# Two-layer hybrid transformer: windowed attention, gated linear attention, gates and MLP

A Trainium2 kernel in Tile, and a series of changes to it. Each change is traced through the code, then its result is given.

Each of the two layers normalises and modulates `x` into a high and low float32r pair `H`, then `mix` computes attention with a sink in the `at` pool and gated linear attention in the `gl` pool. `gla` gates the attention branch, `merge` gates the other and adds the two, `project_out` adds the residual, and `mlp` works in eight chunks of 512 hidden columns. Weights other than `w_mod` and `w_decay` pass through `unit`, which loads `raw` by DMA and splits it into `whi` and `wlo`; each such product is three float32r matmuls into a PSUM tile, read out by ScalarE or VectorE. Python generators (`branch`, `gate`, `mod_group`) place the matmuls of one phase between the steps of another. Slots are shared by tag in fixed pools, and a tile's first write waits until the readers of the tile that held its slot have finished.

## The inputs

The reference program's inputs, by name, type and shape:

~~~text
x: float32 [1, 512, 1024]
c: float32 [1, 1024]
ctx: float32 [1, 256, 1024]
c_ctx: float32 [1024]
w_mod: float32 [2, 1024, 6144]
b_mod: float32 [2, 6144]
g_norm1: float32 [2, 1024]
w_in: float32 [2, 1024, 6688]
q_gain: float32 [2, 64]
k_gain: float32 [2, 64]
sink: float32 [2, 16]
w_decay: float32 [2, 2, 16, 512]
b_decay: float32 [2, 2, 512]
gla_gain: float32 [2, 256]
w_branch_attn: float32 [2, 1024, 1024]
w_branch_gla: float32 [2, 1024, 1024]
w_out: float32 [2, 1024, 1024]
g_norm2: float32 [2, 1024]
w_ff1: float32 [2, 1024, 4096]
w_ff2: float32 [2, 4096, 1024]
~~~

## The kernel

This version passes the check below.

~~~python
import math
from contextlib import ExitStack
import numpy as np
import concourse.bass as bass
from concourse import mybir
F32 = mybir.dt.float32
F32R = mybir.dt.float32r
I32 = mybir.dt.int32
U32 = mybir.dt.uint32
ALU = mybir.AluOpType
ACTF = mybir.ActivationFunctionType
AX = mybir.AxisListType.X
PSUM = bass.MemoryType.PSUM
DRAM = bass.MemoryType.DRAM
D = 1024
KD = D // 128
SEQ = 512
CTX = 256
DEPTH = 2
HD = 64
NKV = 4
GH = 4
DV = 256
DFF = 4096
CH = 512
EPS = 1e-6
NEG = -1e30
O_Q, O_K, O_V, O_GQ, O_GK, O_GV, O_GR, O_GA, O_SA, O_SB = np.cumsum(
    [0, 1024, 256, 256, 512, 512, 1024, 1024, 32, 1024]).tolist()
TOK = SEQ + CTX
class Stream:
    def __init__(self, t, off, col):
        self.T, self.off, self.col = t, off, col
        self.tiles = list(range(off // 128, (off + t) // 128))
LAT = Stream(SEQ, 0, 0)
CTXS = Stream(CTX, SEQ, 1)
class Pair:
    def __init__(self, hi, lo):
        self.hi, self.lo = hi, lo
class Net:
    def __init__(self, tc, io, es):
        self.tc, self.nc, self.io = tc, tc.nc, io
        ent = es.enter_context
        self.cp = ent(tc.tile_pool(name="const", bufs=1))
        self.wp = ent(tc.tile_pool(name="w", bufs=4))
        self.tp = ent(tc.tile_pool(name="t2", bufs=6))
        self.yp = ent(tc.tile_pool(name="y", bufs=2))
        self.pp = ent(tc.tile_pool(name="ps", bufs=1, space=PSUM))
        self.dp = ent(tc.tile_pool(name="dr", bufs=1, space=DRAM))
        self.flip = 0
        self.bg = None
        self.beat = 0
    def tick(self, every=2):
        self.beat += 1
        if self.bg is not None and self.beat % every == 0:
            next(self.bg, None)
    def finish_bg(self):
        for _ in self.bg or ():
            pass
        self.bg = None
    def act(self, out, in_, func, **kw):
        return self.nc.scalar.activation(out=out, in_=in_, func=func, **kw)
    def sub(self, out, a, b, eng=None):
        (eng or self.nc.vector).tensor_tensor(out=out, in0=a, in1=b, op=ALU.subtract)
    def mul(self, out, a, b, eng=None):
        (eng or self.nc.vector).tensor_tensor(out=out, in0=a, in1=b, op=ALU.mult)
    def add(self, out, a, b, eng=None):
        (eng or self.nc.vector).tensor_tensor(out=out, in0=a, in1=b, op=ALU.add)
    def copy(self, out, in_, eng):
        if eng is self.nc.scalar:
            self.act(out, in_, ACTF.Copy)
        else:
            eng.tensor_copy(out=out, in_=in_)
    def either(self):
        self.flip ^= 1
        return self.nc.scalar if self.flip else self.nc.vector
    def wide(self, shape, dt, name):
        return self.yp.tile(shape, dt, name=name, tag="wide")
    def t2(self, shape, name, dt=F32):
        return self.tp.tile(shape, dt, name=name, tag="t2")
    def mm(self):
        return self.pp.tile([128, 512], F32, name="mm", tag="mm", bufs=3)
    def pt(self):
        return self.pp.tile([128, 512], F32, name="pt", tag="pt", bufs=3)
    def pair(self, pool, shape, name, bufs=1):
        t = pool.tile([128, 2, *shape], F32R, name=name, tag=name, bufs=bufs)
        return Pair(t[:, 0], t[:, 1])
    def split(self, dst, src, idx, lo_eng=None):
        h, l = dst.hi[idx], dst.lo[idx]
        self.act(h, src, ACTF.Copy)
        self.sub(l, src, h.bitcast(F32), lo_eng)
    def unit(self, loads, shape=(4, 256), lo_eng=None, part=None):
        raw = self.wp.tile([128, *shape], F32, name="raw", tag="raw", bufs=3)
        hi = self.wp.tile([128, *shape], F32R, name="whi", tag="whi")
        lo = self.wp.tile([128, *shape], F32R, name="wlo", tag="wlo")
        loads(raw)
        idx = (slice(None), slice(None), part or slice(None))
        self.act(hi[idx], raw[idx], ACTF.Copy)
        self.sub(lo[idx], raw[idx], hi[idx].bitcast(F32), lo_eng)
        return Pair(hi, lo)
    def panel(self, w, c0, rows=(0, D), lo_eng=None):
        us = []
        for r in range(rows[0], rows[1], 512):
            src = w[r:r + 512, c0:c0 + 256].rearrange("(k p) c -> p k c", p=128)
            us.append(self.unit(lambda t: self.nc.sync.dma_start(out=t, in_=src), lo_eng=lo_eng))
        return us
    def fm(self, ps, us, f, X, n, t0=0):
        nc = self.nc
        ks = [(u, k) for u in us for k in range(u.hi.shape[1])]
        for i, (u, k) in enumerate(ks):
            wh, wl = u.hi[:, k, f * 128:(f + 1) * 128], u.lo[:, k, f * 128:(f + 1) * 128]
            xh, xl = X.hi[:, i, t0:t0 + n], X.lo[:, i, t0:t0 + n]
            nc.tensor.matmul(ps[:, :n], lhsT=wh, rhs=xh, start=(i == 0), stop=False)
            nc.tensor.matmul(ps[:, :n], lhsT=wh, rhs=xl, start=False, stop=False)
            nc.tensor.matmul(ps[:, :n], lhsT=wl, rhs=xh, start=False, stop=(i == len(ks) - 1))
    def tm(self, ps, us, X, t):
        nc = self.nc
        sl = slice(t * 128, (t + 1) * 128)
        total = 4 * len(us)
        for i in range(total):
            u, k = us[i // 4], i % 4
            xh, xl = X.hi[:, i, sl], X.lo[:, i, sl]
            nc.tensor.matmul(ps, lhsT=xh, rhs=u.hi[:, k], start=(i == 0), stop=False)
            nc.tensor.matmul(ps, lhsT=xh, rhs=u.lo[:, k], start=False, stop=False)
            nc.tensor.matmul(ps, lhsT=xl, rhs=u.hi[:, k], start=False, stop=(i == total - 1))
    def setup(self):
        self.nc.scalar.preload_act_table_set("natural_log_exp_and_others")
        nc, cp, io = self.nc, self.cp, self.io
        self.ident = cp.tile([128, 128], F32, name="ident")
        nc.sync.dma_start(out=self.ident, in_=io["cst_ident"])
        self.ones = cp.tile([128, 128], F32, name="ones")
        nc.gpsimd.memset(self.ones, 1.0 / D)
        self.eps = cp.tile([128, 1], F32, name="eps")
        nc.gpsimd.memset(self.eps, EPS)
        self.one_row = cp.tile([1, 128], F32, name="one_row")
        nc.gpsimd.memset(self.one_row, 1.0)
        self.gd = self.dp.tile([128, 6, TOK], F32, name="gd")
        self.xd = self.dp.tile([128, KD, TOK], F32, name="xd")
        rows = self.t2([16, 128], "crows")
        nc.sync.dma_start(out=rows[0:8], in_=io["c"].rearrange("o (k p) -> (o k) p", p=128))
        nc.sync.dma_start(out=rows[8:16], in_=io["c_ctx"].rearrange("(k p) -> k p", p=128))
        ps = self.pt()
        nc.tensor.transpose(ps[:, 0:16], rows, self.ident[0:16, 0:16])
        ccol = cp.tile([128, 16], F32, name="ccol")
        self.copy(ccol, ps[:, 0:16], nc.vector)
        e = cp.tile([128, 16], F32, name="cexp")
        self.act(e, ccol, ACTF.Exp, scale=-1.0)
        nc.vector.tensor_scalar_add(e, e, 1.0)
        r = cp.tile([128, 16], F32, name="crec")
        nc.vector.reciprocal(out=r, in_=e)
        self.cs = cp.tile([128, KD, 2], F32, name="cs")
        self.mul(self.cs.rearrange("p k s -> p s k"), ccol.rearrange("p (s k) -> p s k", s=2),
                 r.rearrange("p (s k) -> p s k", s=2))
    def load_x(self, pool, x):
        nc, io = self.nc, self.io
        for st, src in ((CTXS, io["ctx"]), (LAT, io["x"])):
            for i, t in enumerate(st.tiles):
                xin = pool.tile([128, D], F32, name="xin", tag="xin", bufs=3)
                nc.sync.dma_start(out=xin, in_=src[0, i * 128:(i + 1) * 128, :])
                for h in range(2):
                    ps = self.pt()
                    for k in range(4):
                        kk = h * 4 + k
                        nc.tensor.transpose(ps[:, k * 128:(k + 1) * 128], xin[:, kk * 128:(kk + 1) * 128], self.ident)
                    self.copy(x[:, h * 4:h * 4 + 4, t * 128:(t + 1) * 128], ps.rearrange("p (k t) -> p k t", k=4),
                              self.either())
    def layer_small(self, l):
        nc, cp, io = self.nc, self.cp, self.io
        rows = self.t2([74, 128], "lrows")
        at = {}
        n = 0
        for nm, ap in (("b_mod", io["b_mod"][l]), ("g1", io["g_norm1"][l]), ("g2", io["g_norm2"][l]),
                       ("bd0", io["b_decay"][l, 0]), ("bd1", io["b_decay"][l, 1]), ("gg", io["gla_gain"][l])):
            k = ap.shape[0] // 128
            nc.sync.dma_start(out=rows[n:n + k], in_=ap.rearrange("(k p) -> k p", p=128))
            at[nm] = (n, n + k)
            n += k
        ps = self.pt()
        nc.tensor.transpose(ps[:, 0:74], rows, self.ident[0:74, 0:74])
        col = cp.tile([128, 74], F32, name="lcol", tag="lcol", bufs=2)
        self.copy(col, ps[:, 0:74], nc.vector)
        self.col = {nm: col[:, a:b] for nm, (a, b) in at.items()}
        self.mod = cp.tile([128, 6, KD, 2], F32, name="mod", tag="mod", bufs=2)
        self.A = {}
        row = self.t2([1, 144], "brow")
        nc.sync.dma_start(out=row[:, 0:64], in_=io["q_gain"][l:l + 1])
        nc.sync.dma_start(out=row[:, 64:128], in_=io["k_gain"][l:l + 1])
        nc.sync.dma_start(out=row[:, 128:144], in_=io["sink"][l:l + 1])
        ps = self.pt()
        nc.tensor.matmul(ps[:, 0:144], lhsT=self.one_row, rhs=row, start=True, stop=True)
        self.gains = cp.tile([128, 2, HD], F32, name="gains", tag="gains", bufs=2)
        self.act(self.gains[:, 0], ps[:, 0:64], ACTF.Copy, scale=HD ** -0.5)
        self.copy(self.gains[:, 1], ps[:, 64:128], nc.vector)
        self.sink = cp.tile([128, 16], F32, name="sink", tag="sink", bufs=2)
        self.copy(self.sink, ps[:, 128:144], nc.vector)
        self.nsink = cp.tile([128, 16], F32, name="nsink", tag="nsink", bufs=2)
        nc.vector.tensor_scalar_mul(self.nsink, self.sink, -1.0)
    def mod_group(self, l, m):
        nc = self.nc
        ps = self.pp.tile([128, 1024], F32, name="S", tag="S")
        for kt in range(KD):
            raw = self.wp.tile([128, D], F32, name="raw", tag="raw", bufs=3)
            nc.sync.dma_start(out=raw, in_=self.io["w_mod"][l, kt * 128:(kt + 1) * 128, m * D:(m + 1) * D])
            for j in range(4):
                nc.tensor.matmul(ps[32 * j:32 * j + 2, 0:256], lhsT=self.cs[:, kt], rhs=raw[:, j * 256:(j + 1) * 256],
                                 start=(kt == 0), stop=(kt == KD - 1))
            if kt < KD - 1:
                yield
        rows = self.t2([128, 256], "mrows")
        nc.gpsimd.memset(rows, 0.0)
        for j in range(4):
            self.copy(rows[32 * j:32 * j + 2], ps[32 * j:32 * j + 2, 0:256], self.either())
        p2 = self.pt()
        for b in range(2):
            nc.tensor.transpose(p2[:, b * 128:(b + 1) * 128], rows[:, b * 128:(b + 1) * 128], self.ident)
        self.add(self.mod[:, m].rearrange("p (j b) s -> p j b s", b=2),
                 p2[:, 0:256].rearrange("p (b j q) -> p j b q", b=2, q=32)[:, :, :, 0:2],
                 self.col["b_mod"][:, m * 8:(m + 1) * 8].rearrange("p (j b o) -> p j b o", b=2, o=1)
                 .to_broadcast([128, 4, 2, 2]))
        if m in (1, 4):
            g = self.col["g1" if m == 1 else "g2"]
            a = self.cp.tile([128, KD, 2], F32, name=f"A{m}", tag=f"A{m}", bufs=2)
            nc.vector.scalar_tensor_tensor(out=a, in0=self.mod[:, m], scalar=1.0,
                                           in1=g.rearrange("p (k o) -> p k o", o=1).to_broadcast([128, KD, 2]),
                                           op0=ALU.add, op1=ALU.mult)
            self.A[1 if m == 1 else 2] = a
        yield
    def norm(self, x, t0, n, which, H):
        nc = self.nc
        tt = slice(t0, t0 + n)
        c = int(t0 >= SEQ)
        A, sh = self.A[which], self.mod[:, 0 if which == 1 else 3]
        acc = self.t2([128, n], "acc")
        for k in range(KD):
            if k == 0:
                self.act(acc, x[:, 0, tt], ACTF.Square)
            else:
                sq = self.t2([128, n], "sq")
                self.act(sq, x[:, k, tt], ACTF.Square)
                self.add(acc, acc, sq)
        ps = self.pt()
        nc.tensor.matmul(ps[:, :n], lhsT=self.ones, rhs=acc, start=True, stop=True)
        rs = self.t2([128, n], "rs")
        self.act(rs, ps[:, :n], ACTF.Ln, bias=self.eps)
        self.act(rs, rs, ACTF.Exp, scale=-0.5)
        for k in range(KD):
            xr = self.t2([128, n], "xr")
            self.mul(xr, x[:, k, tt], rs)
            s, b = A[:, k, c:c + 1], sh[:, k, c:c + 1]
            self.act(H.hi[:, k, tt], xr, ACTF.Identity, scale=s, bias=b)
            nc.vector.tensor_scalar(out=xr, in0=xr, scalar1=s, scalar2=b, op0=ALU.mult, op1=ALU.add)
            self.sub(H.lo[:, k, tt], xr, H.hi[:, k, tt].bitcast(F32), nc.gpsimd if k % 2 else None)
    def attn_consts(self, pool, l):
        nc = self.nc
        self.mask = pool.tile([128, 7, 128], F32, name="mask", bufs=1)
        nc.sync.dma_start(out=self.mask, in_=self.io["cst_mask"])
        rope = self.t2([128, SEQ // 128, 2, HD], "rope")
        nc.sync.dma_start(out=rope, in_=self.io["cst_rope"])
        self.rt = pool.tile([128, 2, SEQ // 128, 2, HD], F32, name="rt", bufs=1)
        for q in range(2):
            g = self.gains[:, q].rearrange("p (o d) -> p o d", o=1).to_broadcast([128, 2 * (SEQ // 128), HD])
            self.mul(self.rt[:, q].rearrange("p t s d -> p (t s) d"), rope.rearrange("p t s d -> p (t s) d"), g, nc.gpsimd)
    def qk_norm(self, pool, ps, q, t):
        nc = self.nc
        p4 = ps[:, 0:256].rearrange("p (h d) -> p h d", d=HD)
        sq = pool.tile([128, 256], F32, name="sq", tag="sq", bufs=1)
        self.act(sq, ps[:, 0:256], ACTF.Square)
        ss = pool.tile([128, 4], F32, name="ss", tag="ss", bufs=2)
        nc.vector.tensor_reduce(out=ss, in_=sq.rearrange("p (h d) -> p h d", d=HD), axis=AX, op=ALU.add)
        self.act(ss, ss, ACTF.Ln, scale=1.0 / HD, bias=self.eps)
        self.act(ss, ss, ACTF.Exp, scale=-0.5)
        xn = pool.tile([128, 4, HD], F32, name="xn", tag="xn", bufs=2)
        self.mul(xn, p4, ss.rearrange("p (h o) -> p h o", o=1).to_broadcast([128, 4, HD]))
        r = pool.tile([128, 4, HD], F32, name="r", tag="r", bufs=2)
        if t >= SEQ // 128:
            g = self.gains[:, q].rearrange("p (o d) -> p o d", o=1).to_broadcast([128, 4, HD])
            self.mul(r, xn, g, nc.gpsimd)
            return r
        c = self.rt[:, q, t, 0].rearrange("p (o d) -> p o d", o=1).to_broadcast([128, 4, HD])
        s = self.rt[:, q, t, 1].rearrange("p (o d) -> p o d", o=1).to_broadcast([128, 4, HD])
        u = pool.tile([128, 4, HD], F32, name="u", tag="u", bufs=1)
        self.mul(r, xn, c, nc.gpsimd)
        self.mul(u, xn, s)
        r8 = r.rearrange("p h (a b i) -> p (h a) b i", b=2, i=16)
        u8 = u.rearrange("p h (a b i) -> p (h a) b i", b=2, i=16)
        self.add(r8, r8, u8[:, :, ::-1, :])
        return r
    def keys(self, pool, H, w, kT, v):
        nc = self.nc
        us = self.panel(w, O_K)
        order = CTXS.tiles + LAT.tiles
        for t in order:
            ps = self.mm()
            self.tm(ps[:, 0:256], us, H, t)
            r = self.qk_norm(pool, ps, 1, t)
            kd = [self.t2([128, NKV, 2, HD], "kd", F32R) for _ in range(2)]
            rb = r.rearrange("p h (o d) -> p h o d", o=1).to_broadcast([128, NKV, 2, HD])
            self.act(kd[0], rb, ACTF.Copy)
            self.sub(kd[1], rb, kd[0].bitcast(F32))
            for s in range(2):
                pt = self.pt()
                for g in range(NKV):
                    nc.tensor.transpose(pt[:, g * 128:(g + 1) * 128],
                                        kd[s][:, g].rearrange("p o d -> p (o d)").bitcast(F32), self.ident)
                self.copy(kT[:, :, s, t * 128:(t + 1) * 128], pt.rearrange("p (g t) -> p g t", g=NKV), self.either())
        us = self.panel(w, O_V)
        for t in order:
            ps = self.mm()
            self.tm(ps[:, 0:256], us, H, t)
            self.copy(v[:, t], ps[:, 0:256], self.either())
    def queries(self, pool, H, us, t):
        nc = self.nc
        ps = self.mm()
        self.tm(ps[:, 0:256], us, H, t)
        r = self.qk_norm(pool, ps, 0, t)
        qh = pool.tile([128, 4, 2, HD], F32R, name="qh", tag="qh", bufs=2)
        self.act(qh[:, :, 0], r, ACTF.Copy)
        self.sub(qh[:, :, 1], r, qh[:, :, 0].bitcast(F32))
        pt = self.pt()
        for h in range(4):
            nc.tensor.transpose(pt[:, h * 128:(h + 1) * 128],
                                qh[:, h].rearrange("p s d -> p (s d)").bitcast(F32), self.ident)
        qT = pool.tile([128, 4, 128], F32R, name="qT", tag="qT", bufs=2)
        self.copy(qT, pt.rearrange("p (h t) -> p h t", h=4), nc.scalar)
        return qT
    def local(self, t):
        return [b for b in range(t - 1, t + 2) if 0 <= b < SEQ // 128] if t < SEQ // 128 else []
    def scores(self, pool, qT, g, t, kT):
        nc = self.nc
        sm = pool.tile([128, 4], F32, name="rmax", tag="rmax", bufs=2)
        nm = pool.tile([128, 4], F32, name="nm", tag="nm", bufs=2)
        den = pool.tile([128, 4], F32, name="den", tag="den", bufs=2)
        es = pool.tile([128, 4], F32, name="es", tag="es", bufs=2)
        near = self.local(t)
        nl = 128 * len(near)
        nk = CTX + nl
        ps_ = []
        if not near:
            S = self.pp.tile([128, 4, CTX], F32, name="S", tag="S")
            for h in range(4):
                for s in range(2):
                    nc.tensor.matmul(S[:, h], lhsT=qT[:, h], rhs=kT[:, g, s, SEQ:TOK], start=(s == 0), stop=(s == 1))
            nc.vector.tensor_reduce(out=sm, in_=S, axis=AX, op=ALU.max)
        else:
            m0 = 1 if t == 0 else 3 if t == SEQ // 128 - 1 else 0
            mask = self.mask[:, m0:m0 + nk // 128].rearrange("p a b -> p (a b)")
            l0, c0, s0 = (512, 256, 256) if m0 == 3 else (512 - nl, 512, 512 - nl)
        for h in range(4):
            p = pool.tile([128, 640], F32, name="p", tag="p", bufs=7)
            ps_.append(p)
            if near:
                S = self.pp.tile([128, 1024], F32, name="S", tag="S")
                for s in range(2):
                    nc.tensor.matmul(S[:, l0:l0 + nl], lhsT=qT[:, h], rhs=kT[:, g, s, near[0] * 128:near[0] * 128 + nl],
                                     start=(s == 0), stop=(s == 1))
                for s in range(2):
                    nc.tensor.matmul(S[:, c0:c0 + CTX], lhsT=qT[:, h], rhs=kT[:, g, s, SEQ:TOK],
                                     start=(s == 0), stop=(s == 1))
                nc.vector.tensor_tensor_reduce(out=p[:, :nk], in0=S[:, s0:s0 + nk], in1=mask, scale=1.0, scalar=-3e38,
                                               op0=ALU.add, op1=ALU.max, accum_out=sm[:, h:h + 1])
        hs = slice(g * 4, g * 4 + 4)
        nc.vector.scalar_tensor_tensor(out=nm, in0=sm, scalar=-1.0, in1=self.nsink[:, hs], op0=ALU.mult, op1=ALU.min)
        for h in range(4):
            src = ps_[h][:, :nk] if near else S[:, h]
            self.act(ps_[h][:, :nk], src, ACTF.Exp, bias=nm[:, h:h + 1], accum_out=den[:, h:h + 1])
        self.add(es, self.sink[:, hs], nm)
        self.act(es, es, ACTF.Exp)
        self.add(den, den, es)
        nc.vector.reciprocal(out=den, in_=den)
        for h in range(4):
            nc.vector.tensor_scalar_mul(ps_[h][:, :nk], ps_[h][:, :nk], den[:, h:h + 1])
        return ps_
    def values(self, pool, ps_, g, t, v, A):
        nc = self.nc
        ctx = CTXS.tiles
        keys = ctx + self.local(t) if t == SEQ // 128 - 1 else self.local(t) + ctx
        po = self.pt()
        for i, b in enumerate(keys):
            pt = self.pt()
            for h in range(4):
                nc.tensor.transpose(pt[:, h * 128:(h + 1) * 128], ps_[h][:, i * 128:(i + 1) * 128], self.ident)
            pT = self.t2([128, 512], "pT")
            self.copy(pT, pt, self.either())
            for s in range(2):
                nc.tensor.matmul(po[s * 64:(s + 1) * 64, 0:256], lhsT=v[:, b, g * HD:(g + 1) * HD],
                                 rhs=pT[:, s * 256:(s + 1) * 256], start=(i == 0), stop=(i == len(keys) - 1))
        src = po[:, 0:256].rearrange("p (a t) -> p a t", a=2)
        self.split(A, src, (slice(None), slice(None), slice(t * 128, (t + 1) * 128)))
    def attention(self, pool, H, l, kT, v, ya, sts, gates):
        w = self.io["w_in"][l]
        tiles = [t for st in sts for t in st.tiles]
        steps = [(g, t) for g in range(NKV) for t in tiles]
        As, us, qT, ps_ = {}, None, {}, {}
        fills = []
        def start(i):
            nonlocal us
            g, t = steps[i]
            if t == tiles[0]:
                us = self.panel(w, O_Q + g * 256, lo_eng=self.nc.gpsimd)
            qT[i] = self.queries(pool, H, us, t)
        def end(i):
            g, t = steps[i]
            if t == tiles[0]:
                while fills:
                    for _ in fills.pop(0):
                        pass
                As[g] = self.pair(pool, [2, sts[-1].off + sts[-1].T], "ag", 1)
            self.values(pool, ps_.pop(i), g, t, v, As[g])
            if t == tiles[-1]:
                fills.append(self.branch(self.attn_unit(l, g), As[g], ya, g == 0, sts))
        start(0)
        for i, (g, t) in enumerate(steps):
            if i + 1 < len(steps):
                start(i + 1)
            ps_[i] = self.scores(pool, qT.pop(i), g, t, kT)
            if i:
                end(i - 1)
            for _ in range(3):
                if fills and next(fills[0], self) is self:
                    fills.pop(0)
            if not fills and i % (len(steps) // 4) in (2, 3):
                next(gates, None)
        end(len(steps) - 1)
        for f in [*fills, gates]:
            for _ in f:
                pass
    def sigmoid(self, out, ps):
        self.act(out, ps, ACTF.Exp, scale=-1.0)
        self.act(out, out, ACTF.Ln, bias=1.0)
        self.act(out, out, ACTF.Exp, scale=-1.0)
    def gate(self, H, l, off, p, sts, use):
        us = self.panel(self.io["w_in"][l], off + p * 256)
        for f in range(2):
            for st in sts:
                ps = self.mm()
                self.fm(ps, us, f, H, st.T, st.off)
                s = self.t2([128, st.T], "sg")
                self.sigmoid(s, ps[:, :st.T])
                use(p * 2 + f, st, s)
            self.tick()
        yield
    def attn_unit(self, l, g):
        w = self.io["w_branch_attn"][l, g * 256:(g + 1) * 256].rearrange("(s h d) c -> s d h c", s=2, h=2)
        def make(c):
            def loads(t):
                for s in range(2):
                    self.nc.sync.dma_start(out=t[s * 64:(s + 1) * 64], in_=w[s, :, :, c * 512:(c + 1) * 512])
            return self.unit(loads, shape=(2, 512))
        return make
    def gla_unit(self, l, hd):
        w = self.io["w_branch_gla"][l, hd * 256:(hd + 1) * 256].rearrange("(k p) c -> p k c", p=128)
        def make(c):
            return self.unit(lambda t: self.nc.sync.dma_start(out=t, in_=w[:, :, c * 512:(c + 1) * 512]), shape=(2, 512))
        return make
    def branch(self, make, X, y, first, sts):
        for c in range(2):
            u = make(c)
            for f in range(4):
                j = c * 4 + f
                for st in sts:
                    tt = slice(st.off, st.off + st.T)
                    ps = self.mm()
                    self.fm(ps, [u], f, X, st.T, st.off)
                    if first:
                        self.copy(y[:, j, tt], ps[:, :st.T], self.nc.scalar)
                    else:
                        self.add(y[:, j, tt], ps[:, :st.T], y[:, j, tt])
                self.tick()
                yield
    def project_out(self, Y, l, xn, groups):
        nc = self.nc
        for part in groups:
            for p in range(4):
                us = self.panel(self.io["w_out"][l], p * 256)
                for f in range(2):
                    j = p * 2 + f
                    for t0, n in part:
                        c = int(t0 >= SEQ)
                        xo = self.t2([128, n], "xold")
                        nc.sync.dma_start(out=xo, in_=self.xd[:, j, t0:t0 + n])
                        ps = self.mm()
                        self.fm(ps, us, f, Y, n, t0)
                        nc.vector.scalar_tensor_tensor(out=xn[:, j, t0:t0 + n], in0=ps[:, :n],
                                                       scalar=self.mod[:, 2, j, c:c + 1], in1=xo,
                                                       op0=ALU.mult, op1=ALU.add)
    def gla_consts(self, pool, l):
        nc = self.nc
        self.ml2 = pool.tile([128, 128], F32, name="ml2", bufs=1)
        nc.sync.dma_start(out=self.ml2, in_=self.io["cst_ml2"])
        self.later = pool.tile([128, 128], I32, name="later", bufs=1)
        nc.sync.dma_start(out=self.later, in_=self.io["cst_later"])
        self.reset = pool.tile([128, SEQ], F32, name="reset", bufs=1)
        nc.gpsimd.memset(self.reset, 1.0)
        nc.gpsimd.memset(self.reset.rearrange("p (s t) -> p s t", t=128)[:, :, 0:1], 0.0)
        self.wd = []
        for d in range(2):
            raw = self.t2([128, 512], "wdraw")
            nc.gpsimd.memset(raw, 0.0)
            for b in range(3):
                nc.sync.dma_start(out=raw[32 * b + 16 * d:32 * b + 16 * d + 16], in_=self.io["w_decay"][l, d])
            wd = pool.tile([128, 512], F32R, name=f"wd{d}", bufs=1)
            nc.vector.tensor_copy(out=wd, in_=raw)
            hi = self.t2([128, 512], "wdhi")
            nc.vector.tensor_copy(out=hi[64:96], in_=wd[64:96].bitcast(F32))
            self.sub(wd[64:96], raw[64:96], hi[64:96])
            self.wd.append(wd)
    def gla_low(self, pool, H, l):
        nc = self.nc
        def loads(t):
            src = self.io["w_in"][l][:, O_GA:O_GA + 32].rearrange("(k p) c -> p k c", p=128)
            for r in range(4):
                nc.sync.dma_start(out=t[:, :, r * 32:(r + 1) * 32], in_=src)
        u = self.unit(loads, shape=(8, 128))
        ga = pool.tile([128, TOK], F32R, name="ga", bufs=1)
        for st in (CTXS, LAT):
            tt = slice(st.off, st.off + st.T)
            ps = self.mm()
            self.fm(ps, [u], 0, H, st.T, st.off)
            self.act(ga[:, tt], ps[:, :st.T], ACTF.Copy)
            hi = self.t2([128, st.T], "gahi")
            nc.vector.tensor_copy(out=hi[32:64], in_=ga[32:64, tt].bitcast(F32))
            self.sub(ga[32:64, tt], ps[32:64, :st.T], hi[32:64])
        return ga
    def decay(self, st, pool, ga, hd, d):
        nc, T, NT = self.nc, st.T, len(st.tiles)
        ps = self.pt()
        nc.tensor.matmul(ps[:, :T], lhsT=self.wd[d][:, hd * 128:(hd + 1) * 128], rhs=ga[:, st.off:st.off + T],
                         start=True, stop=True)
        b = self.col[f"bd{d}"][:, hd:hd + 1]
        a = self.t2([128, T], "az")
        self.act(a, ps[:, :T], ACTF.Abs, bias=b)
        m = self.t2([128, T], "mz")
        nc.vector.tensor_scalar(out=m, in0=ps[:, :T], scalar1=b, scalar2=0.0, op0=ALU.add, op1=ALU.min)
        self.act(a, a, ACTF.Exp, scale=-1.0)
        self.act(a, a, ACTF.Ln, bias=1.0)
        self.sub(m, m, a)
        pf = self.t2([128, T], "pf")
        src, dst = (m, pf) if d == 0 else (m[:, ::-1], pf[:, ::-1])
        nc.vector.tensor_tensor_scan(out=dst, data0=self.reset[:, :T], data1=src, initial=0.0, op0=ALU.mult, op1=ALU.add)
        p3 = pf.rearrange("p (s t) -> p s t", t=128)
        e1 = pool.tile([128, NT, 1], F32, name="e1", tag=f"e1{d}", bufs=2)
        e2 = pool.tile([128, NT, 1], F32, name="e2", tag=f"e2{d}", bufs=2)
        mid, last = (63, 127) if d == 0 else (64, 0)
        nc.vector.tensor_copy(out=e1, in_=p3[:, :, mid:mid + 1])
        self.sub(p3, p3, e1.to_broadcast([128, NT, 128]))
        self.act(e2, p3[:, :, last:last + 1], ACTF.Exp, scale=1.0 / 16)
        self.act(e1, e1, ACTF.Exp, scale=1.0 / 16)
        ep = self.t2([128, T], "ep")
        en = self.t2([128, T], "en")
        self.act(ep, pf, ACTF.Exp, scale=1.0 / 16)
        self.act(en, pf, ACTF.Exp, scale=-1.0 / 16)
        return ep, en, e1, e2
    def gla_project(self, pool, H, l, hd, sts):
        nc = self.nc
        w = self.io["w_in"][l]
        us = []
        for u in range(2):
            def loads(t, u=u):
                for j, o in ((0, O_GQ), (1, O_GK)):
                    nc.sync.dma_start(out=t[:, :, j * 128:(j + 1) * 128],
                                      in_=w[u * 512:(u + 1) * 512, o + hd * 128:o + (hd + 1) * 128]
                                      .rearrange("(k p) c -> p k c", p=128))
            us.append(self.unit(loads))
        ks = pool.tile([128, TOK], F32, name="ks", tag="ks", bufs=1)
        qs = pool.tile([128, TOK], F32, name="qs", tag="qs", bufs=1)
        for st in (CTXS, LAT):
            tt = slice(st.off, st.off + st.T)
            ps = self.mm()
            self.fm(ps, us, 1, H, st.T, st.off)
            self.copy(ks[:, tt], ps[:, :st.T], self.either())
            self.tick()
            if st in sts:
                ps = self.mm()
                self.fm(ps, us, 0, H, st.T, st.off)
                self.act(qs[:, tt], ps[:, :st.T], ACTF.Copy, scale=128.0 ** -0.5)
                self.tick()
        us = self.panel(w, O_GV + hd * 256)
        v = pool.tile([128, TOK // 128, DV], F32, name="gv", tag="gv", bufs=1)
        for t in CTXS.tiles + LAT.tiles:
            ps = self.mm()
            self.tm(ps[:, 0:256], us, H, t)
            self.copy(v[:, t], ps[:, 0:256], self.either())
            self.tick()
        return qs, ks, v
    def gla_scan(self, st, pool, ga, hd, qs, ks, v, sfin, full):
        nc, T = self.nc, st.T
        first = st is CTXS
        tt = slice(st.off, st.off + T)
        nm = "c" if first else "l"
        qd, kd, S = [], [], []
        for d in range(2):
            ep, en, e1, e2 = self.decay(st, pool, ga, hd, d)
            if full:
                q = qs[:, tt] if d else pool.tile([128, T], F32, name="qd", tag=f"qd{nm}", bufs=1)
                self.mul(q, qs[:, tt], ep, nc.gpsimd)
                qd.append(q)
            k = ks[:, tt] if d else pool.tile([128, T], F32, name="kd", tag=f"kd{nm}", bufs=1)
            self.mul(k, ks[:, tt], en)
            kd.append(k)
            order = list(range(len(st.tiles)))[::1 if d == 0 else -1]
            states = {}
            prev = None
            for i, s in enumerate(order):
                cur = None
                if i or not first:
                    cur = pool.tile([128, DV], F32, name="st", tag=f"st{d}", bufs=4)
                    if i:
                        nc.vector.tensor_scalar(out=cur, in0=prev, scalar1=e2[:, order[i - 1]], scalar2=e1[:, s],
                                                op0=ALU.mult, op1=ALU.mult)
                    else:
                        nc.vector.tensor_scalar_mul(cur, sfin[:, d], e1[:, s])
                states[s] = cur
                if i == len(order) - 1 and not first:
                    break
                pt = self.pt()
                nc.tensor.transpose(pt[:, 0:128], k[:, s * 128:(s + 1) * 128], self.ident)
                kt = pool.tile([128, 128], F32, name="kt", tag="kt", bufs=2)
                self.copy(kt, pt[:, 0:128], self.either())
                pu = self.pt()
                nc.tensor.matmul(pu[:, 0:256], lhsT=kt, rhs=v[:, st.tiles[s]], start=True, stop=True)
                prev = pool.tile([128, DV], F32, name="upd", tag="upd", bufs=2)
                if cur is None:
                    self.copy(prev, pu[:, 0:256], nc.vector)
                else:
                    self.add(prev, pu[:, 0:256], cur)
                if i == len(order) - 1:
                    nc.vector.tensor_scalar_mul(sfin[:, d], prev, e2[:, s])
            S.append(states)
        return qd, kd, S
    def gla_read(self, st, pool, qd, kd, S, v, sg, G):
        nc = self.nc
        n = len(st.tiles)
        on = pool.tile([128, n, DV], F32, name="on", tag="on", bufs=1)
        for s in range(n):
            sl = slice(s * 128, (s + 1) * 128)
            pa = self.pt()
            for d in range(2):
                nc.tensor.matmul(pa[:, d * 128:(d + 1) * 128], lhsT=kd[d][:, sl], rhs=qd[d][:, sl], start=True, stop=True)
            a = pool.tile([128, 128], F32, name="a", tag="a", bufs=2)
            self.mul(a, pa[:, 0:128], self.ml2)
            nc.vector.copy_predicated(a, self.later.bitcast(U32), pa[:, 128:256])
            po = self.pt()
            mms = [(a, v[:, st.tiles[s]])] + [(qd[d][:, sl], S[d][s]) for d in range(2) if S[d][s] is not None]
            for i, (x, y) in enumerate(mms):
                nc.tensor.matmul(po[:, 0:256], lhsT=x, rhs=y, start=(i == 0), stop=(i == len(mms) - 1))
            ss = pool.tile([128, 1], F32, name="gss", tag="gss", bufs=2)
            self.act(on[:, s], po[:, 0:256], ACTF.Square, accum_out=ss)
            self.act(ss, ss, ACTF.Ln, scale=1.0 / DV, bias=self.eps)
            self.act(ss, ss, ACTF.Exp, scale=-0.5)
            nc.vector.tensor_scalar_mul(on[:, s], po[:, 0:256], ss)
        for f in range(2):
            pt = self.pt()
            for s in range(n):
                nc.tensor.transpose(pt[:, s * 128:(s + 1) * 128], on[:, s, f * 128:(f + 1) * 128], self.ident)
            o = self.t2([128, st.T], "glo")
            self.mul(o, pt[:, :st.T], sg[f])
            self.split(G, o, (slice(None), f, slice(st.off, st.off + st.T)))
    def gla(self, pool, H, l, ya, yb, sts):
        nc = self.nc
        w = self.io["w_in"][l]
        ga = self.gla_low(pool, H, l)
        fill = iter(())
        def use(j, st, s):
            tt = slice(st.off, st.off + st.T)
            self.mul(ya[:, j, tt], ya[:, j, tt], s, nc.gpsimd)
        for hd in range(GH):
            qs, ks, v = self.gla_project(pool, H, l, hd, sts)
            sfin = pool.tile([128, 2, DV], F32, name="sfin", tag="sfin", bufs=1)
            scans = {}
            for st in (CTXS, LAT):
                scans[st] = self.gla_scan(st, pool, ga, hd, qs, ks, v, sfin, st in sts)
            for _ in fill:
                pass
            us = self.panel(w, O_GR + hd * 256)
            sg = {}
            for st in sts:
                for f in range(2):
                    ps = self.mm()
                    self.fm(ps, us, f, H, st.T, st.off)
                    s = pool.tile([128, st.T], F32, name="sgr", tag=f"sgr{st.col}{f}", bufs=1)
                    self.sigmoid(s, ps[:, :st.T])
                    nc.vector.scalar_tensor_tensor(out=s, in0=ps[:, :st.T], scalar=self.col["gg"][:, f:f + 1], in1=s,
                                                   op0=ALU.mult, op1=ALU.mult)
                    sg[st, f] = s
                    self.tick()
            G = self.pair(pool, [2, sts[-1].off + sts[-1].T], "G")
            for st in sts:
                self.gla_read(st, pool, *scans[st], v, [sg[st, f] for f in range(2)], G)
            for _ in self.gate(H, l, O_SA, hd, sts, use):
                pass
            fill = self.branch(self.gla_unit(l, hd), G, yb, hd == 0, sts)
        return fill
    def mix(self, l, x, H, sts, groups):
        tc, io = self.tc, self.io
        for t0, n in [(SEQ, CTX), (0, 256), (256, 256)]:
            self.norm(x, t0, n, 1, H)
        if l == 0:
            self.nc.sync.dma_start(out=self.xd, in_=x)
        with tc.tile_pool(name="at", bufs=1, reuse_waits="tile") as pool:
            self.attn_consts(pool, l)
            kT = self.wide([128, NKV, 2, TOK], F32R, "kT")
            v = pool.tile([128, TOK // 128, 256], F32, name="v", bufs=1)
            self.keys(pool, H, io["w_in"][l], kT, v)
            ya = self.wide([128, KD, TOK], F32, "ya")
            self.attention(pool, H, l, kT, v, ya, sts, self.gates_early(H, l, sts))
        with tc.tile_pool(name="gl", bufs=1, reuse_waits="tile") as pool:
            self.gla_consts(pool, l)
            if l == 0:
                self.bg = self.mods(0, (2, 3, 4, 5))
            yb = self.wide([128, KD, TOK], F32, "yb")
            fill = self.gla(pool, H, l, ya, yb, sts)
            for _ in fill:
                pass
        return ya, yb
    def merge(self, l, H, ya, yb, Y, sts):
        def use(j, st, s):
            tt = slice(st.off, st.off + st.T)
            y = yb[:, j, tt]
            self.mul(y, y, s)
            self.add(y, y, ya[:, j, tt], self.nc.gpsimd)
            self.split(Y, y, (slice(None), j, tt))
        for j in range(6):
            for st in sts:
                s = self.t2([128, st.T], "sg")
                self.nc.sync.dma_start(out=s, in_=self.gd[:, j, st.off:st.off + st.T])
                use(j, st, s)
        for _ in self.gate(H, l, O_SB, 3, sts, use):
            pass
    def gates_early(self, H, l, sts):
        def keep(j, st, s):
            self.nc.sync.dma_start(out=self.gd[:, j, st.off:st.off + st.T], in_=s)
        for p in range(3):
            yield from self.gate(H, l, O_SB, p, sts, keep)
    def relu2(self, ps, n, hid, f, t0):
        tt = slice(t0, t0 + n)
        r = self.t2([128, n], "r")
        self.act(r, ps[:, :n], ACTF.Relu)
        self.act(hid.hi[:, f, tt], r, ACTF.Square)
        self.mul(r, r, r)
        self.sub(hid.lo[:, f, tt], r, hid.hi[:, f, tt].bitcast(F32))
    def mlp(self, l, x, H, groups, done):
        nc, io, tc = self.nc, self.io, self.tc
        width = max(t0 + n for part in groups for t0, n in part)
        whole = [(0, SEQ)] + ([(SEQ, CTX)] if width > SEQ else [])
        halves = [g for part in groups for g in part]
        nch = DFF // CH
        with tc.tile_pool(name="ml", bufs=1, reuse_waits="tile") as pool:
            for ch in range(nch):
                hid = self.pair(pool, [4, width], "hid", 2)
                for p in range(2):
                    us = self.panel(io["w_ff1"][l], ch * CH + p * 256)
                    for f in range(2):
                        for t0, n in (halves if ch == 0 else whole):
                            ps = self.mm()
                            self.fm(ps, us, f, H, n, t0)
                            self.relu2(ps, n, hid, p * 2 + f, t0)
                        self.tick()
                for part in (groups if ch == nch - 1 else [whole]):
                    for p in range(4):
                        us = self.panel(io["w_ff2"][l], p * 256, rows=(ch * CH, (ch + 1) * CH), lo_eng=nc.gpsimd)
                        for f in range(2):
                            j = p * 2 + f
                            for t0, n in part:
                                c, xx = int(t0 >= SEQ), x[:, j, t0:t0 + n]
                                ps = self.mm()
                                self.fm(ps, us, f, hid, n, t0)
                                nc.vector.scalar_tensor_tensor(out=xx, in0=ps[:, :n],
                                                               scalar=self.mod2[:, 5, j, c:c + 1], in1=xx,
                                                               op0=ALU.mult, op1=ALU.add)
                            self.tick()
                    if ch == nch - 1:
                        done(part)
    def output(self, pool, x, t0, n):
        nc = self.nc
        for t in range(t0 // 128, (t0 + n) // 128):
            o = pool.tile([128, D], F32, name="o", tag="o", bufs=2)
            for h in range(2):
                ps = self.pt()
                for k in range(4):
                    nc.tensor.transpose(ps[:, k * 128:(k + 1) * 128], x[:, h * 4 + k, t * 128:(t + 1) * 128], self.ident)
                self.copy(o[:, h * 512:(h + 1) * 512], ps, self.either())
            nc.sync.dma_start(out=self.io["out"][0, t * 128:(t + 1) * 128, :], in_=o)
    def mods(self, l, ms):
        for m in ms:
            yield from self.mod_group(l, m)
    def mods_next(self, l):
        self.layer_small(l)
        yield
        yield from self.mods(l, range(6))
    def run(self):
        tc, nc = self.tc, self.nc
        self.setup()
        x = self.wide([128, KD, TOK], F32, "x")
        self.layer_small(0)
        with tc.tile_pool(name="in", bufs=2, reuse_waits="tile") as pool:
            self.load_x(pool, x)
            for _ in self.mods(0, (1, 0)):
                pass
        for l in range(DEPTH):
            last = l == DEPTH - 1
            sts = [LAT] if last else [LAT, CTXS]
            groups = [[(0, 256)], [(256, 256)]] if last else [[(SEQ, CTX), (0, 256)], [(256, 256)]]
            with tc.tile_pool(name="h", bufs=1, side="right", reuse_waits="tile") as hp:
                H = self.pair(hp, [KD, TOK], "H")
                ya, yb = self.mix(l, x, H, sts, groups)
                width = SEQ if last else TOK
                ypool = tc.tile_pool(name="yp", bufs=1, reuse_waits="tile")
                yp = ypool.__enter__()
                Y = self.pair(yp, [KD, width], "Y")
                self.merge(l, H, ya, yb, Y, sts)
                self.finish_bg()
            with tc.tile_pool(name="h2", bufs=1, side="right", reuse_waits="tile") as hp:
                x = self.wide([128, KD, TOK], F32, "x")
                self.project_out(Y, l, x, groups)
                ypool.__exit__(None, None, None)
                h2 = self.pair(hp, [KD, width], "h2")
                for part in groups:
                    for t0, n in part:
                        self.norm(x, t0, n, 2, h2)
                self.mod2 = self.mod
                if not last:
                    self.bg = self.mods_next(l + 1)
                def done(part):
                    for t0, n in part:
                        if not last:
                            nc.sync.dma_start(out=self.xd[:, :, t0:t0 + n], in_=x[:, :, t0:t0 + n])
                        else:
                            self.output(op, x, t0, n)
                with tc.tile_pool(name="ou", bufs=2) as op:
                    self.mlp(l, x, h2, groups, done)
                self.finish_bg()
def hybrid_kernel(tc, io):
    with ExitStack() as es:
        Net(tc, io, es).run()
def shape_constants():
    i = np.arange(128)
    mask = np.zeros((128, 7, 128), np.float32)
    mask[:, 0] = mask[:, 5] = np.where(i[None, :] >= i[:, None], 0.0, NEG)
    mask[:, 2] = np.where(i[None, :] <= i[:, None], 0.0, NEG)
    inv = (np.float32(10000.0) ** (-np.arange(16, dtype=np.float32) * np.float32(2.0) / np.float32(32))).astype(np.float32)
    t = np.arange(SEQ)
    ang = [(pos.astype(np.float32)[:, None] * inv[None, :]).astype(np.float32) for pos in (t // 64, t % 64)]
    cos = np.concatenate([np.cos(a) for a in ang for _ in range(2)], axis=1).astype(np.float32)
    sin = np.concatenate([s * np.sin(a) for a in ang for s in (1.0, -1.0)], axis=1).astype(np.float32)
    rope = np.stack([cos, sin], axis=1).reshape(SEQ // 128, 128, 2, 64).transpose(1, 0, 2, 3)
    return {
        "cst_ident": np.eye(128, dtype=np.float32),
        "cst_mask": mask,
        "cst_ml2": (1.0 + np.eye(128)).astype(np.float32),
        "cst_later": (i[:, None] > i[None, :]).astype(np.int32),
        "cst_rope": np.ascontiguousarray(rope, np.float32),
    }
_INS = ["x", "c", "ctx", "c_ctx", "w_mod", "b_mod", "g_norm1", "w_in", "q_gain", "k_gain", "sink", "w_decay", "b_decay",
        "gla_gain", "w_branch_attn", "w_branch_gla", "w_out", "g_norm2", "w_ff1", "w_ff2"]
def kernel(**inputs):
    import concourse.bacc as _bacc
    import concourse.tile as _tile
    from concourse.bass_utils import run_bass_kernel_spmd as _run
    nc = _bacc.Bacc("TRN2", target_bir_lowering=False, num_devices=1, dynamic_dma_scratch_size=1024)
    given = {n: np.ascontiguousarray(inputs[n]) for n in _INS} | shape_constants()
    arrays, io = {}, {}
    for name, a in given.items():
        arrays[f"in_{name}"] = a
        io[name] = nc.dram_tensor(f"in_{name}", a.shape, mybir.dt.from_np(a.dtype), kind="ExternalInput").ap()
    io["out"] = nc.dram_tensor("out_0", (1, SEQ, D), F32, kind="ExternalOutput").ap()
    with _tile.TileContext(nc) as tc:
        hybrid_kernel(tc, io)
    r = _run(nc, [arrays], core_ids=[0])
    return np.asarray(r.results[0]["out_0"])
~~~

## The check

Each version is built for the chip and then run in the instruction-level simulator with its race detector on. The run must end, and the outputs must be finite and agree with the reference within bounds. A version can fail by a data race (a PSUM bank conflict among them), a semaphore race, a deadlock, NaN or inf, wrong values, a read of memory that it has not written, or a refusal by the build. The simulator fills memory that was never written with NaN and refuses most reads of bytes that still belong to an earlier tile. Tile gives a tile its slot at its first write; tiles of one tag take their slots in the order in which the code first writes them, while other ready work may be reordered; a deadlock over slots is found when the kernel is built.

## Change 1, to the kernel above

~~~diff
--- before.py
+++ after.py
@@ -438,7 +438,7 @@
                 self.sigmoid(s, ps[:, :st.T])
                 use(p * 2 + f, st, s)
             self.tick()
-        yield
+            yield
     def attn_unit(self, l, g):
         w = self.io["w_branch_attn"][l, g * 256:(g + 1) * 256].rearrange("(s h d) c -> s d h c", s=2, h=2)
         def make(c):
@@ -591,10 +591,10 @@
         for d in range(2):
             ep, en, e1, e2 = self.decay(st, pool, ga, hd, d)
             if full:
-                q = qs[:, tt] if d else pool.tile([128, T], F32, name="qd", tag=f"qd{nm}", bufs=1)
+                q = pool.tile([128, T], F32, name="qd", tag=f"qd{nm}{d}", bufs=1)
                 self.mul(q, qs[:, tt], ep, nc.gpsimd)
                 qd.append(q)
-            k = ks[:, tt] if d else pool.tile([128, T], F32, name="kd", tag=f"kd{nm}", bufs=1)
+            k = pool.tile([128, T], F32, name="kd", tag=f"kd{nm}{d}", bufs=1)
             self.mul(k, ks[:, tt], en)
             kd.append(k)
             order = list(range(len(st.tiles)))[::1 if d == 0 else -1]
~~~

The change moves the `yield` in `gate` inside the loop over `f`, and gives `gla_scan` separate `qd` and `kd` tiles for each direction in place of writing over `qs` and `ks`. Two things are to be checked: whether a `gate` panel held across a `yield` leaves enough `whi` and `wlo` slots for later units, and whether the `gl` pool with its added tags fits in SBUF.

The line `if not fills and i % (len(steps) // 4) in (2, 3):` pulls `gates` at two successive steps of a group, so a panel opened for `f=0` at the first is read last at the second. Over that span `whi` and `wlo` hold two query units and two gate units. With four tiles per group `start(i + 1)` opens the next query panel in between, but the old panel's last `tm` stands one step earlier. `end` has drained `fills` one step before the pulls, so no `branch` unit is open and four slots suffice.

While `gl` is open in layer 0, `const` takes 4.7 KiB per partition, `w` 44, `t2` 12, `wide` 48 and `H` 48, together 156.7. In `gl`, `G` takes 12, `st0` and `st1` 8, the `sgr` tags 6, `gv` 6, `ga`, `qs` and `ks` 9, and the smaller tiles 17.3. The `qd` and `kd` tags are now eight, 12 KiB in place of 6. `gl` needs 70.3 and the sum is 227.0. The Trainium skill ("SBUF — State Buffer") gives 224 KiB, so the pool cannot be placed.

Verdict: the build refuses it.

Result: the version was refused by the build.

~~~text
ValueError: Not enough space for pool "gl" with 70.3125 kb per partition, max_allocated=0 in MemoryType.SB. There was 66.1875 kb per partition left
  Pool allocated at kernel.py:706
  line 867, in kernel: hybrid_kernel(tc, io)
  line 833, in hybrid_kernel: with ExitStack() as es:
~~~

## Change 2, to the kernel above

~~~diff
--- before.py
+++ after.py
@@ -401,9 +401,6 @@
         def end(i):
             g, t = steps[i]
             if t == tiles[0]:
-                while fills:
-                    for _ in fills.pop(0):
-                        pass
                 As[g] = self.pair(pool, [2, sts[-1].off + sts[-1].T], "ag", 1)
             self.values(pool, ps_.pop(i), g, t, v, As[g])
             if t == tiles[-1]:
@@ -418,7 +415,7 @@
             for _ in range(3):
                 if fills and next(fills[0], self) is self:
                     fills.pop(0)
-            if not fills and i % (len(steps) // 4) in (2, 3):
+            if i % (len(steps) // 6) == 1:
                 next(gates, None)
         end(len(steps) - 1)
         for f in [*fills, gates]:
~~~

The change removes the loop in `end` that drains `fills` before a new `ag` pair is made, and advances `gates` at fixed steps whether or not `fills` is empty. Two things are to be checked: whether the pending `branch` reads of the old `ag` can finish before the next group's `split` needs its single slot, and whether `gate` panels find `whi` and `wlo` slots beside an open `branch` unit.

A group's `branch` is appended at the first step of the next group, and three pulls a step spread its eight passes over three steps. The new `ag` is made at the second of them, so its first `split` stands before the last five passes. Those read the old `ag`, a weight unit and an `mm` bank and write `ya`; none needs the new `ag`. The waiting `split` pins one `po`, and the next step's `po` a second of three `pt` banks, which leaves one for transposes. The passes go ahead and the slot comes free.

`gate` yields only after both `f`, so a panel opens and ends within one pull. In layer 0 the pulls at steps 1, 5 and 9, and in layer 1 those at steps 1 and 3, meet no open `branch`: two query and two gate units. In layer 1, step 5 has two query units, the `c=1` unit and the first gate unit in four slots. Both gate accumulations start on that unit and take two `mm` banks. `start(7)` takes the third, reads the query panel for the last time and frees two slots for the second gate unit.

Verdict: it passes the check.

Result: the version passed the check.

## Change 3, to the kernel above

~~~diff
--- before.py
+++ after.py
@@ -199,7 +199,7 @@
         nc = self.nc
         ps = self.pp.tile([128, 1024], F32, name="S", tag="S")
         for kt in range(KD):
-            raw = self.wp.tile([128, D], F32, name="raw", tag="raw", bufs=3)
+            raw = self.wp.tile([128, D], F32, name="raw", tag="raw")
             nc.sync.dma_start(out=raw, in_=self.io["w_mod"][l, kt * 128:(kt + 1) * 128, m * D:(m + 1) * D])
             for j in range(4):
                 nc.tensor.matmul(ps[32 * j:32 * j + 2, 0:256], lhsT=self.cs[:, kt], rhs=raw[:, j * 256:(j + 1) * 256],
~~~

The change drops `bufs=3` from the `raw` tile in `mod_group`, so that this call takes the default of four from pool `w`. Two things are to be checked: whether the `raw` tiles of `mod_group` and `unit`, which share one tag, agree on its number of slots, and whether SBUF has room for every `raw` slot while the largest phase pools are open.

`mod_group` now calls `self.wp.tile([128, D], F32, name="raw", tag="raw")` and takes the four slots of `tc.tile_pool(name="w", bufs=4)`. `unit` still passes `bufs=3` with the same pool and the same tag. Tiles of one tag share one set of slots, so the tag has a single count. `run` exhausts `self.mods(0, (1, 0))` before the layer loop, which gives the tag four. `mix` then calls `self.keys`, whose `us = self.panel(w, O_K)` reaches `unit`, and its `raw` asks for three. The two calls contradict each other, and the build refuses the second while the kernel is still being traced.

Four `raw` slots of 4 KiB bring `w` to 48 KiB. With `const` 4.7, `t2` 12, `wide` 48 and `H` 48 that is 160.7, and the tiles of `gl` in layer 0 add 64.3. The sum of 225.0 passes the 224 KiB of a partition, a second fault. `keys` stands under the `at` pool, before `gl` is opened, so the slot count is met first.

Verdict: the build refuses it.

Result: the version was refused by the build.

~~~text
AssertionError: In a pool, same tags must have the same bufs, align_bytes and offset, but bufs 3 != 4 or align_bytes 32 != 32 or offset None != None for raw
  line 703, in mix: self.keys(pool, H, io["w_in"][l], kT, v)
  line 290, in keys: us = self.panel(w, O_K)
  line 105, in panel: us.append(self.unit(lambda t: self.nc.sync.dma_start(out=t, in_=src), lo_eng=lo_eng))
  line 93, in unit: raw = self.wp.tile([128, *shape], F32, name="raw", tag="raw", bufs=3)
~~~

## Change 4, on top of change 2

~~~diff
--- before.py
+++ after.py
@@ -90,7 +90,7 @@
         self.act(h, src, ACTF.Copy)
         self.sub(l, src, h.bitcast(F32), lo_eng)
     def unit(self, loads, shape=(4, 256), lo_eng=None, part=None):
-        raw = self.wp.tile([128, *shape], F32, name="raw", tag="raw", bufs=3)
+        raw = self.wp.tile([128, *shape], F32, name="raw", tag="raw")
         hi = self.wp.tile([128, *shape], F32R, name="whi", tag="whi")
         lo = self.wp.tile([128, *shape], F32R, name="wlo", tag="wlo")
         loads(raw)
@@ -134,9 +134,10 @@
         nc.gpsimd.memset(self.eps, EPS)
         self.one_row = cp.tile([1, 128], F32, name="one_row")
         nc.gpsimd.memset(self.one_row, 1.0)
-        self.gd = self.dp.tile([128, 6, TOK], F32, name="gd")
+        self.mrows = cp.tile([128, 256], F32, name="mrows")
+        nc.gpsimd.memset(self.mrows, 0.0)
         self.xd = self.dp.tile([128, KD, TOK], F32, name="xd")
-        rows = self.t2([16, 128], "crows")
+        rows = cp.tile([16, 128], F32, name="crows")
         nc.sync.dma_start(out=rows[0:8], in_=io["c"].rearrange("o (k p) -> (o k) p", p=128))
         nc.sync.dma_start(out=rows[8:16], in_=io["c_ctx"].rearrange("(k p) -> k p", p=128))
         ps = self.pt()
@@ -401,7 +402,7 @@
         def end(i):
             g, t = steps[i]
             if t == tiles[0]:
-                As[g] = self.pair(pool, [2, sts[-1].off + sts[-1].T], "ag", 1)
+                As[g] = self.pair(pool, [2, sts[-1].off + sts[-1].T], "ag", 2)
             self.values(pool, ps_.pop(i), g, t, v, As[g])
             if t == tiles[-1]:
                 fills.append(self.branch(self.attn_unit(l, g), As[g], ya, g == 0, sts))
@@ -412,13 +413,11 @@
             ps_[i] = self.scores(pool, qT.pop(i), g, t, kT)
             if i:
                 end(i - 1)
-            for _ in range(3):
+            for _ in range(2):
                 if fills and next(fills[0], self) is self:
                     fills.pop(0)
-            if i % (len(steps) // 6) == 1:
-                next(gates, None)
         end(len(steps) - 1)
-        for f in [*fills, gates]:
+        for f in fills:
             for _ in f:
                 pass
     def sigmoid(self, out, ps):
@@ -435,7 +434,6 @@
                 self.sigmoid(s, ps[:, :st.T])
                 use(p * 2 + f, st, s)
             self.tick()
-        yield
     def attn_unit(self, l, g):
         w = self.io["w_branch_attn"][l, g * 256:(g + 1) * 256].rearrange("(s h d) c -> s d h c", s=2, h=2)
         def make(c):
@@ -588,10 +586,10 @@
         for d in range(2):
             ep, en, e1, e2 = self.decay(st, pool, ga, hd, d)
             if full:
-                q = qs[:, tt] if d else pool.tile([128, T], F32, name="qd", tag=f"qd{nm}", bufs=1)
+                q = pool.tile([128, T], F32, name="qd", tag=f"qd{nm}{d}", bufs=1)
                 self.mul(q, qs[:, tt], ep, nc.gpsimd)
                 qd.append(q)
-            k = ks[:, tt] if d else pool.tile([128, T], F32, name="kd", tag=f"kd{nm}", bufs=1)
+            k = pool.tile([128, T], F32, name="kd", tag=f"kd{nm}{d}", bufs=1)
             self.mul(k, ks[:, tt], en)
             kd.append(k)
             order = list(range(len(st.tiles)))[::1 if d == 0 else -1]
@@ -683,8 +681,7 @@
             G = self.pair(pool, [2, sts[-1].off + sts[-1].T], "G")
             for st in sts:
                 self.gla_read(st, pool, *scans[st], v, [sg[st, f] for f in range(2)], G)
-            for _ in self.gate(H, l, O_SA, hd, sts, use):
-                pass
+            self.gate(H, l, O_SA, hd, sts, use)
             fill = self.branch(self.gla_unit(l, hd), G, yb, hd == 0, sts)
         return fill
     def mix(self, l, x, H, sts, groups):
@@ -699,7 +696,7 @@
             v = pool.tile([128, TOK // 128, 256], F32, name="v", bufs=1)
             self.keys(pool, H, io["w_in"][l], kT, v)
             ya = self.wide([128, KD, TOK], F32, "ya")
-            self.attention(pool, H, l, kT, v, ya, sts, self.gates_early(H, l, sts))
+            self.attention(pool, H, l, kT, v, ya, sts)
         with tc.tile_pool(name="gl", bufs=1, reuse_waits="tile") as pool:
             self.gla_consts(pool, l)
             if l == 0:
@@ -716,18 +713,8 @@
             self.mul(y, y, s)
             self.add(y, y, ya[:, j, tt], self.nc.gpsimd)
             self.split(Y, y, (slice(None), j, tt))
-        for j in range(6):
-            for st in sts:
-                s = self.t2([128, st.T], "sg")
-                self.nc.sync.dma_start(out=s, in_=self.gd[:, j, st.off:st.off + st.T])
-                use(j, st, s)
-        for _ in self.gate(H, l, O_SB, 3, sts, use):
-            pass
-    def gates_early(self, H, l, sts):
-        def keep(j, st, s):
-            self.nc.sync.dma_start(out=self.gd[:, j, st.off:st.off + st.T], in_=s)
-        for p in range(3):
-            yield from self.gate(H, l, O_SB, p, sts, keep)
+        for p in range(4):
+            self.gate(H, l, O_SB, p, sts, use)
     def relu2(self, ps, n, hid, f, t0):
         tt = slice(t0, t0 + n)
         r = self.t2([128, n], "r")
~~~

The change moves the early gates back into `merge`, turns `gate` into a plain function, drops `gd`, doubles `ag`, gives `unit` the default `raw` slots and adds per-direction `qd` and `kd` tiles. Two things are to be checked: whether the call of `attention` in `mix` matches the parameters `attention` declares and uses, and whether SBUF holds the larger `raw`, `ag`, `qd` and `kd` tags.

`attention` is declared with `ya, sts, gates`, and `gates` has no default. `mix` now calls `self.attention(pool, H, l, kT, v, ya, sts)`, one argument short. That is a fault, but the call stands after `self.keys(pool, H, io["w_in"][l], kT, v)`.

Four `raw` slots bring `w` to 48 KiB, and `mrows` and `crows` bring `const` to 6.2. With `t2` 12, `wide` 48 and `H` 48 that is 162.2, and `gl` with eight `qd` and `kd` tags needs 70.3. The sum of 232.5 passes the 224 KiB of a partition. This is a further fault, and `gl` too is opened after `keys`.

The count of the `raw` tag comes earlier. `mod_group` still asks for `bufs=3`, while `unit` now gives no count and takes four from `tc.tile_pool(name="w", bufs=4)`. `run` exhausts `self.mods(0, (1, 0))` before `mix`, so the tag already has three slots. In `keys`, `us = self.panel(w, O_K)` then makes its first `unit`, which asks for four under the same tag, and the build refuses that call.

Verdict: the build refuses it.

Result: the version was refused by the build.

~~~text
AssertionError: In a pool, same tags must have the same bufs, align_bytes and offset, but bufs 4 != 3 or align_bytes 32 != 32 or offset None != None for raw
  line 697, in mix: self.keys(pool, H, io["w_in"][l], kT, v)
  line 291, in keys: us = self.panel(w, O_K)
  line 105, in panel: us.append(self.unit(lambda t: self.nc.sync.dma_start(out=t, in_=src), lo_eng=lo_eng))
  line 93, in unit: raw = self.wp.tile([128, *shape], F32, name="raw", tag="raw")
~~~

## Change 5, on top of change 2

~~~diff
--- before.py
+++ after.py
@@ -134,9 +134,11 @@
         nc.gpsimd.memset(self.eps, EPS)
         self.one_row = cp.tile([1, 128], F32, name="one_row")
         nc.gpsimd.memset(self.one_row, 1.0)
+        self.mrows = cp.tile([128, 256], F32, name="mrows")
+        nc.gpsimd.memset(self.mrows, 0.0)
         self.gd = self.dp.tile([128, 6, TOK], F32, name="gd")
         self.xd = self.dp.tile([128, KD, TOK], F32, name="xd")
-        rows = self.t2([16, 128], "crows")
+        rows = cp.tile([16, 128], F32, name="crows")
         nc.sync.dma_start(out=rows[0:8], in_=io["c"].rearrange("o (k p) -> (o k) p", p=128))
         nc.sync.dma_start(out=rows[8:16], in_=io["c_ctx"].rearrange("(k p) -> k p", p=128))
         ps = self.pt()
@@ -166,7 +168,7 @@
                               self.either())
     def layer_small(self, l):
         nc, cp, io = self.nc, self.cp, self.io
-        rows = self.t2([74, 128], "lrows")
+        rows = cp.tile([74, 128], F32, name="lrows", tag="lrows")
         at = {}
         n = 0
         for nm, ap in (("b_mod", io["b_mod"][l]), ("g1", io["g_norm1"][l]), ("g2", io["g_norm2"][l]),
@@ -182,7 +184,7 @@
         self.col = {nm: col[:, a:b] for nm, (a, b) in at.items()}
         self.mod = cp.tile([128, 6, KD, 2], F32, name="mod", tag="mod", bufs=2)
         self.A = {}
-        row = self.t2([1, 144], "brow")
+        row = cp.tile([1, 144], F32, name="brow", tag="brow")
         nc.sync.dma_start(out=row[:, 0:64], in_=io["q_gain"][l:l + 1])
         nc.sync.dma_start(out=row[:, 64:128], in_=io["k_gain"][l:l + 1])
         nc.sync.dma_start(out=row[:, 128:144], in_=io["sink"][l:l + 1])
@@ -206,13 +208,11 @@
                                  start=(kt == 0), stop=(kt == KD - 1))
             if kt < KD - 1:
                 yield
-        rows = self.t2([128, 256], "mrows")
-        nc.gpsimd.memset(rows, 0.0)
         for j in range(4):
-            self.copy(rows[32 * j:32 * j + 2], ps[32 * j:32 * j + 2, 0:256], self.either())
+            self.copy(self.mrows[32 * j:32 * j + 2], ps[32 * j:32 * j + 2, 0:256], self.either())
         p2 = self.pt()
         for b in range(2):
-            nc.tensor.transpose(p2[:, b * 128:(b + 1) * 128], rows[:, b * 128:(b + 1) * 128], self.ident)
+            nc.tensor.transpose(p2[:, b * 128:(b + 1) * 128], self.mrows[:, b * 128:(b + 1) * 128], self.ident)
         self.add(self.mod[:, m].rearrange("p (j b) s -> p j b s", b=2),
                  p2[:, 0:256].rearrange("p (b j q) -> p j b q", b=2, q=32)[:, :, :, 0:2],
                  self.col["b_mod"][:, m * 8:(m + 1) * 8].rearrange("p (j b o) -> p j b o", b=2, o=1)
@@ -435,7 +435,7 @@
                 self.sigmoid(s, ps[:, :st.T])
                 use(p * 2 + f, st, s)
             self.tick()
-        yield
+            yield
     def attn_unit(self, l, g):
         w = self.io["w_branch_attn"][l, g * 256:(g + 1) * 256].rearrange("(s h d) c -> s d h c", s=2, h=2)
         def make(c):
@@ -588,10 +588,10 @@
         for d in range(2):
             ep, en, e1, e2 = self.decay(st, pool, ga, hd, d)
             if full:
-                q = qs[:, tt] if d else pool.tile([128, T], F32, name="qd", tag=f"qd{nm}", bufs=1)
+                q = pool.tile([128, T], F32, name="qd", tag=f"qd{nm}{d}", bufs=1)
                 self.mul(q, qs[:, tt], ep, nc.gpsimd)
                 qd.append(q)
-            k = ks[:, tt] if d else pool.tile([128, T], F32, name="kd", tag=f"kd{nm}", bufs=1)
+            k = pool.tile([128, T], F32, name="kd", tag=f"kd{nm}{d}", bufs=1)
             self.mul(k, ks[:, tt], en)
             kd.append(k)
             order = list(range(len(st.tiles)))[::1 if d == 0 else -1]
~~~

The change moves small row tiles into the `const` pool with one persistent `mrows`, makes `gate` yield after each `f`, and gives `gla_scan` per-direction `qd` and `kd` tiles. Two things are to be checked: whether SBUF holds the added `const` and `gl` tiles, and whether `whi` and `wlo` slots suffice when a `gate` panel stays live across steps that start `branch` units and query panels.

`const` gains `mrows` at 1 KiB, `crows` and `lrows` at 0.5 each and `brow` at 0.56, and reaches 7.2 KiB. With `w` 44, `t2` 12, `wide` 48 and `H` 48 that is 159.2. In `gl`, `G` takes 12, `st0` and `st1` 8, the `sgr` tags 6, `gv` 6, `ga`, `qs` and `ks` 9, the eight `qd` and `kd` tags 12 and the smaller tiles 17.3, together 70.3. The sum is 229.5 against the 224 KiB per partition that the Trainium skill ("SBUF — State Buffer") gives, so `gl` cannot be placed.

In layer 0 the second `gate` panel opens at step 9 and is read last at step 13. `start(12)` opens a query panel at step 11, which fills all four `whi` slots. At step 12 a `branch` unit needs a fifth. The gate's second `f` and the later queries take `mm` tiles behind that branch's first one, so neither panel is released: a deadlock, the second fault. Scheduling hands out slots as `TileContext` is left, after `hybrid_kernel` has closed every pool, so the size is met first.

Verdict: the build refuses it.

Result: the version was refused by the build.

~~~text
ValueError: Not enough space for pool "gl" with 70.3125 kb per partition, max_allocated=0 in MemoryType.SB. There was 63.625 kb per partition left
  Pool allocated at kernel.py:703
  line 864, in kernel: hybrid_kernel(tc, io)
  line 830, in hybrid_kernel: with ExitStack() as es:
~~~

## Change 6, to the kernel above

~~~diff
--- before.py
+++ after.py
@@ -166,7 +166,7 @@
                               self.either())
     def layer_small(self, l):
         nc, cp, io = self.nc, self.cp, self.io
-        rows = self.t2([74, 128], "lrows")
+        rows = cp.tile([74, 128], F32, name="lrows", tag="lrows")
         at = {}
         n = 0
         for nm, ap in (("b_mod", io["b_mod"][l]), ("g1", io["g_norm1"][l]), ("g2", io["g_norm2"][l]),
~~~

The change allocates the `lrows` tile of `layer_small` from the `const` pool, under its own tag with one slot, in place of the shared `t2` tag. Two things are to be checked: whether SBUF has room for the extra `const` tile while the largest phase pools are open, and whether the first layer's transpose has released the `lrows` slot before the second `layer_small` loads it.

The `lrows` tile of `[74, 128]` fp32 takes 0.5 KiB per partition, which brings `const` from 4.7 to 5.2 KiB. With `w` 44, `t2` 12, `wide` 48 and `H` or `h2` 48 that is 157.2. Beside it stand in turn `at` with 57.3, `gl` with 64.3, `yp` with 48, and `ml` with `ou` at no more than 48. The largest total is 221.5. Of the 224 KiB in the Trainium skill ("SBUF — State Buffer"), `dynamic_dma_scratch_size=1024` takes 1, so 223 remain and every phase fits.

Six DMAs write 48 + 8 + 8 + 4 + 4 + 2 = 74 rows, the whole tile. Its one reader is `nc.tensor.transpose(ps[:, 0:74], rows, self.ident[0:74, 0:74])`, which needs `ident` and a `pt` bank and nothing traced later. The second `layer_small` is reached through `self.mods_next(l + 1)`, pulled by `tick` in layer 0's `mlp`. Its first DMA takes the slot after that transpose has completed. The release waits on no work of the second layer, so there is no circle and no early overwrite.

Verdict: it passes the check.

Result: the version passed the check.
